# Reordering of ScalarE and VectorE work in the plain feed-forward tiles, and of the first-product copy in the tile pairs

A Trainium2 kernel in raw Bass, reviewed for correctness before it was run.

## The reference

~~~python
import jax, jax.numpy as jnp
from jax import lax
import numpy as np
import math
D_MODEL = 1024
BATCH = 1
SEQ = 512
DEPTH = 1
D_MIX = D_MODEL
D_A = D_MIX // 2
D_B = D_MIX - D_A
CHUNK = 128
H_A = 4
HD_A = D_A // H_A
H_B = 4
HD_B = D_B // H_B
CONV_W = 31
D_FF = 4 * D_MODEL
IN_COLS = 2 * D_A + 2 * D_B
EPS = 1e-6
def rms_norm(x, g):
    xf = x.astype(jnp.float32)
    y = xf * lax.rsqrt(jnp.mean(xf * xf, axis=-1, keepdims=True) + EPS)
    return (y * g.astype(jnp.float32)).astype(x.dtype)
def layer_norm(x, g, b):
    xf = x.astype(jnp.float32)
    mu = jnp.mean(xf, axis=-1, keepdims=True)
    var = jnp.mean(jnp.square(xf - mu), axis=-1, keepdims=True)
    y = (xf - mu) * lax.rsqrt(var + EPS)
    return (y * g.astype(jnp.float32) + b.astype(jnp.float32)).astype(x.dtype)
def spatial_gating(u_a, v_a, ln_g, ln_b, w_s, b_s):
    bsz, seq, _ = u_a.shape
    u = jax.nn.gelu(u_a, approximate=False)
    v = layer_norm(jax.nn.gelu(v_a, approximate=False), ln_g, ln_b)
    v = v.reshape(bsz, seq // CHUNK, CHUNK, H_A, HD_A)
    mask = jnp.tril(jnp.ones((CHUNK, CHUNK), dtype=w_s.dtype))
    w = w_s * mask[None]
    mixed = jnp.einsum('hts,bcshd->bcthd', w, v)
    mixed = mixed + jnp.transpose(b_s)[None, None, :, :, None]
    return u * mixed.reshape(bsz, seq, D_A)
def conformer_conv(val_b, gate_b, conv_w, conv_b, ln_g, ln_b):
    bsz, seq, _ = val_b.shape
    g = val_b * jax.nn.sigmoid(gate_b)
    c = lax.conv_general_dilated(
        g, conv_w[:, None, :].astype(g.dtype),
        window_strides=(1,), padding=[(CONV_W - 1, 0)],
        dimension_numbers=('NWC', 'WIO', 'NWC'),
        feature_group_count=D_B)
    c = c + conv_b
    c = layer_norm(c.reshape(bsz, seq, H_B, HD_B),
                   ln_g.reshape(H_B, HD_B), ln_b.reshape(H_B, HD_B))
    return jax.nn.silu(c).reshape(bsz, seq, D_B)
def first_inputs(seed: int = 0) -> dict:
    key = jax.random.key(seed)
    ks = jax.random.split(key, 20)
    f32 = jnp.float32
    nrm = lambda k, shape, scale: jax.random.normal(k, shape, f32) * scale
    return {
        "x": jax.random.normal(ks[0], (BATCH, SEQ, D_MODEL), f32),
        "norm1_g": 1.0 + nrm(ks[1], (DEPTH, D_MODEL), 0.05),
        "w_in": nrm(ks[2], (DEPTH, D_MODEL, IN_COLS), D_MODEL ** -0.5),
        "sgu_ln_g": 1.0 + nrm(ks[3], (DEPTH, D_A), 0.05),
        "sgu_ln_b": nrm(ks[4], (DEPTH, D_A), 0.02),
        "sgu_w": nrm(ks[5], (DEPTH, H_A, CHUNK, CHUNK), CHUNK ** -0.5),
        "sgu_b": 1.0 + nrm(ks[6], (DEPTH, H_A, CHUNK), 0.1),
        "conv_w": nrm(ks[7], (DEPTH, CONV_W, D_B), CONV_W ** -0.5),
        "conv_b": nrm(ks[8], (DEPTH, D_B), 0.02),
        "conv_ln_g": 1.0 + nrm(ks[9], (DEPTH, D_B), 0.05),
        "conv_ln_b": nrm(ks[10], (DEPTH, D_B), 0.02),
        "w_out": nrm(ks[11], (DEPTH, D_MIX, D_MODEL), D_MIX ** -0.5),
        "norm2_g": 1.0 + nrm(ks[12], (DEPTH, D_MODEL), 0.05),
        "w_ff1": nrm(ks[13], (DEPTH, D_MODEL, D_FF), D_MODEL ** -0.5),
        "w_ff2": nrm(ks[14], (DEPTH, D_FF, D_MODEL), D_FF ** -0.5),
        "final_g": 1.0 + nrm(ks[15], (D_MODEL,), 0.05),
    }
def first_block(x, norm1_g, w_in, sgu_ln_g, sgu_ln_b, sgu_w, sgu_b, conv_w, conv_b,
              conv_ln_g, conv_ln_b, w_out, norm2_g, w_ff1, w_ff2, final_g):
    for l in range(DEPTH):
        h = rms_norm(x, norm1_g[l])
        proj = jnp.einsum('bsd,dc->bsc', h, w_in[l])
        u_a = proj[..., :D_A]
        v_a = proj[..., D_A:2 * D_A]
        val_b = proj[..., 2 * D_A:2 * D_A + D_B]
        gate_b = proj[..., 2 * D_A + D_B:]
        a_out = spatial_gating(u_a, v_a, sgu_ln_g[l], sgu_ln_b[l], sgu_w[l], sgu_b[l])
        b_out = conformer_conv(val_b, gate_b, conv_w[l], conv_b[l],
                               conv_ln_g[l], conv_ln_b[l])
        mix = jnp.concatenate([a_out, b_out], axis=-1)
        x = x + jnp.einsum('bsc,cd->bsd', mix, w_out[l])
        h = rms_norm(x, norm2_g[l])
        f = jnp.square(jax.nn.relu(jnp.einsum('bsd,df->bsf', h, w_ff1[l])))
        x = x + jnp.einsum('bsf,fd->bsd', f, w_ff2[l])
    return rms_norm(x, final_g)
HEAD_DIM = 64
DSA_HEADS = 8
DIFF_HEADS = 4
DIFF_DIM = 64
IDX_HEADS = 8
IDX_DIM = 64
TOPK_MAX = 256
D_FF_2 = 4 * D_MODEL
ROPE_THETA = 10000.0
Q_BLOCK = 128
NEG = -1e30
DSA_W = DSA_HEADS * HEAD_DIM
DIFF_W = DIFF_HEADS * 2 * DIFF_DIM
MIX_W = DSA_W + DIFF_W
IN_SIZES = (DSA_W, DSA_W, DSA_W,
            IDX_HEADS * IDX_DIM, IDX_DIM, IDX_HEADS,
            DIFF_W, DIFF_W, DIFF_W)
IN_COLS_2 = int(sum(IN_SIZES))
SPLIT_POINTS = tuple(int(v) for v in np.cumsum(IN_SIZES)[:-1])
f32 = jnp.float32
def rmsnorm(x, g):
    xf = x.astype(f32)
    y = xf * lax.rsqrt(jnp.mean(xf * xf, axis=-1, keepdims=True) + EPS)
    return (y * g.astype(f32)).astype(x.dtype)
def rope_tables(seq, dim):
    inv = 1.0 / (ROPE_THETA ** (jnp.arange(0, dim, 2, dtype=f32) / dim))
    ang = jnp.arange(seq, dtype=f32)[:, None] * inv[None, :]
    return jnp.cos(ang), jnp.sin(ang)
def apply_rope(x, cos, sin):
    xf = x.astype(f32)
    x1, x2 = jnp.split(xf, 2, axis=-1)
    c = cos[None, :, None, :]
    s = sin[None, :, None, :]
    return jnp.concatenate([x1 * c - x2 * s, x2 * c + x1 * s], axis=-1).astype(x.dtype)
def dsa_attention(q, k, v, q_idx, k_idx, w_idx):
    B, S, H, Dh = q.shape
    topk = min(TOPK_MAX, S // 4)
    n_blocks = S // Q_BLOCK
    key_pos = jnp.arange(S)
    k_idx_f = k_idx.astype(f32)
    idx_scale = (IDX_HEADS ** -0.5) * (IDX_DIM ** -0.5)
    def block(i):
        start = i * Q_BLOCK
        qpos = start + jnp.arange(Q_BLOCK)
        qi = lax.dynamic_slice_in_dim(q_idx, start, Q_BLOCK, axis=1).astype(f32)
        wi = lax.dynamic_slice_in_dim(w_idx, start, Q_BLOCK, axis=1).astype(f32)
        logits = jnp.einsum('bqhd,bsd->bqhs', qi, k_idx_f)
        score = jnp.einsum('bqhs,bqh->bqs', jax.nn.relu(logits), wi) * idx_scale
        causal = key_pos[None, :] <= qpos[:, None]
        score = jnp.where(causal[None], score, -jnp.inf)
        _, sel = lax.top_k(score, topk)
        valid = sel <= qpos[None, :, None]
        k_sel = jax.vmap(lambda a, ib: a[ib])(k, sel).astype(f32)
        v_sel = jax.vmap(lambda a, ib: a[ib])(v, sel).astype(f32)
        qb = lax.dynamic_slice_in_dim(q, start, Q_BLOCK, axis=1).astype(f32)
        s = jnp.einsum('bqhd,bqkhd->bhqk', qb, k_sel) * (Dh ** -0.5)
        s = jnp.where(valid[:, None], s, NEG)
        p = jax.nn.softmax(s, axis=-1)
        o = jnp.einsum('bhqk,bqkhd->bqhd', p, v_sel)
        return o.astype(q.dtype)
    out = lax.map(block, jnp.arange(n_blocks))
    return out.transpose(1, 0, 2, 3, 4).reshape(B, S, H, Dh)
def diff_attention(q1, q2, k1, k2, v, lam):
    B, S, H, Dd = q1.shape
    n_blocks = S // Q_BLOCK
    key_pos = jnp.arange(S)
    k1f, k2f, vf = k1.astype(f32), k2.astype(f32), v.astype(f32)
    def block(i):
        start = i * Q_BLOCK
        qpos = start + jnp.arange(Q_BLOCK)
        causal = (key_pos[None, :] <= qpos[:, None])[None, None]
        def probs(qh, kf):
            qb = lax.dynamic_slice_in_dim(qh, start, Q_BLOCK, axis=1).astype(f32)
            s = jnp.einsum('bqhd,bshd->bhqs', qb, kf) * (Dd ** -0.5)
            return jax.nn.softmax(jnp.where(causal, s, NEG), axis=-1)
        p = probs(q1, k1f) - lam * probs(q2, k2f)
        o = jnp.einsum('bhqs,bshe->bqhe', p, vf)
        return o.astype(v.dtype)
    out = lax.map(block, jnp.arange(n_blocks))
    return out.transpose(1, 0, 2, 3, 4).reshape(B, S, H, 2 * Dd)
def second_inputs(seed: int = 0) -> dict:
    key = jax.random.key(seed)
    ks = jax.random.split(key, 16)
    nrm = jax.random.normal
    x = nrm(ks[0], (BATCH, SEQ, D_MODEL), f32)
    w_in = nrm(ks[1], (DEPTH, D_MODEL, IN_COLS_2), f32) * D_MODEL ** -0.5
    w_out = nrm(ks[2], (DEPTH, MIX_W, D_MODEL), f32) * MIX_W ** -0.5
    w_up = nrm(ks[3], (DEPTH, D_MODEL, D_FF_2), f32) * D_MODEL ** -0.5
    w_down = nrm(ks[4], (DEPTH, D_FF_2, D_MODEL), f32) * D_FF_2 ** -0.5
    g_pre_mix = 1.0 + 0.02 * nrm(ks[5], (DEPTH, D_MODEL), f32)
    g_post_mix = 1.0 + 0.02 * nrm(ks[6], (DEPTH, D_MODEL), f32)
    g_pre_mlp = 1.0 + 0.02 * nrm(ks[7], (DEPTH, D_MODEL), f32)
    g_post_mlp = 1.0 + 0.02 * nrm(ks[8], (DEPTH, D_MODEL), f32)
    g_diff_sub = 1.0 + 0.02 * nrm(ks[9], (DEPTH, 2 * DIFF_DIM), f32)
    lambda_q1 = 0.1 * nrm(ks[10], (DEPTH, DIFF_DIM), f32)
    lambda_k1 = 0.1 * nrm(ks[11], (DEPTH, DIFF_DIM), f32)
    lambda_q2 = 0.1 * nrm(ks[12], (DEPTH, DIFF_DIM), f32)
    lambda_k2 = 0.1 * nrm(ks[13], (DEPTH, DIFF_DIM), f32)
    return {"x": x, "w_in": w_in, "w_out": w_out, "w_up": w_up, "w_down": w_down,
            "g_pre_mix": g_pre_mix, "g_post_mix": g_post_mix,
            "g_pre_mlp": g_pre_mlp, "g_post_mlp": g_post_mlp,
            "g_diff_sub": g_diff_sub,
            "lambda_q1": lambda_q1, "lambda_k1": lambda_k1,
            "lambda_q2": lambda_q2, "lambda_k2": lambda_k2}
def second_block(x, w_in, w_out, w_up, w_down, g_pre_mix, g_post_mix, g_pre_mlp,
              g_post_mlp, g_diff_sub, lambda_q1, lambda_k1, lambda_q2, lambda_k2):
    B, S, _ = x.shape
    cos, sin = rope_tables(S, HEAD_DIM)
    for layer in range(DEPTH):
        h = rmsnorm(x, g_pre_mix[layer])
        proj = jnp.einsum('bsd,dc->bsc', h, w_in[layer])
        (q_a, k_a, v_a, q_i, k_i, w_i, q_d, k_d, v_d) = jnp.split(proj, SPLIT_POINTS, axis=-1)
        q_a = apply_rope(q_a.reshape(B, S, DSA_HEADS, HEAD_DIM), cos, sin)
        k_a = apply_rope(k_a.reshape(B, S, DSA_HEADS, HEAD_DIM), cos, sin)
        v_a = v_a.reshape(B, S, DSA_HEADS, HEAD_DIM)
        q_i = apply_rope(q_i.reshape(B, S, IDX_HEADS, IDX_DIM), cos, sin)
        k_i = apply_rope(k_i.reshape(B, S, 1, IDX_DIM), cos, sin)[:, :, 0]
        o_a = dsa_attention(q_a, k_a, v_a, q_i, k_i, w_i)
        q_d = q_d.reshape(B, S, DIFF_HEADS, 2, DIFF_DIM)
        k_d = k_d.reshape(B, S, DIFF_HEADS, 2, DIFF_DIM)
        v_d = v_d.reshape(B, S, DIFF_HEADS, 2 * DIFF_DIM)
        q1 = apply_rope(q_d[:, :, :, 0], cos, sin)
        q2 = apply_rope(q_d[:, :, :, 1], cos, sin)
        k1 = apply_rope(k_d[:, :, :, 0], cos, sin)
        k2 = apply_rope(k_d[:, :, :, 1], cos, sin)
        lam_init = 0.8 - 0.6 * math.exp(-0.3 * layer)
        lam = (jnp.exp(jnp.sum(lambda_q1[layer].astype(f32) * lambda_k1[layer].astype(f32)))
               - jnp.exp(jnp.sum(lambda_q2[layer].astype(f32) * lambda_k2[layer].astype(f32)))
               + lam_init)
        o_d = diff_attention(q1, q2, k1, k2, v_d, lam)
        o_d = (rmsnorm(o_d, g_diff_sub[layer]).astype(f32) * (1.0 - lam_init)).astype(x.dtype)
        mix = jnp.concatenate([o_a.reshape(B, S, DSA_W), o_d.reshape(B, S, DIFF_W)], axis=-1)
        y = jnp.einsum('bsc,cd->bsd', mix, w_out[layer])
        x = x + rmsnorm(y, g_post_mix[layer])
        h = rmsnorm(x, g_pre_mlp[layer])
        u = jax.nn.relu(jnp.einsum('bsd,df->bsf', h, w_up[layer]))
        y = jnp.einsum('bsf,fd->bsd', u * u, w_down[layer])
        x = x + rmsnorm(y, g_post_mlp[layer])
    return x
def setup_inputs(seed=0):
    out = dict(first_inputs(seed))
    for name, value in second_inputs(seed + 1).items():
        if name != "x":
            out[name + "_2"] = value
    return out
def reference(
    x, norm1_g, w_in, sgu_ln_g, sgu_ln_b, sgu_w, sgu_b, conv_w, conv_b, conv_ln_g, conv_ln_b,
    w_out, norm2_g, w_ff1, w_ff2, final_g, w_in_2, w_out_2, w_up_2, w_down_2, g_pre_mix_2,
    g_post_mix_2, g_pre_mlp_2, g_post_mlp_2, g_diff_sub_2, lambda_q1_2, lambda_k1_2,
    lambda_q2_2, lambda_k2_2,
):
    x = first_block(
        x, norm1_g, w_in, sgu_ln_g, sgu_ln_b, sgu_w, sgu_b, conv_w, conv_b, conv_ln_g,
        conv_ln_b, w_out, norm2_g, w_ff1, w_ff2, final_g,
    )
    return second_block(
        x, w_in_2, w_out_2, w_up_2, w_down_2, g_pre_mix_2, g_post_mix_2, g_pre_mlp_2,
        g_post_mlp_2, g_diff_sub_2, lambda_q1_2, lambda_k1_2, lambda_q2_2, lambda_k2_2,
    )
_drawn_inputs = setup_inputs
def setup_inputs(seed=0):
    import zlib
    import numpy as np
    out = dict(_drawn_inputs(seed))
    spreads = {}
    factors = {'sgu_ln_g': 9.54,
     'sgu_ln_b': 23.607,
     'conv_ln_b': 3.391,
     'g_post_mix_2': 3.989,
     'g_pre_mlp_2': 12.617,
     'g_post_mlp_2': 45.136,
     'g_diff_sub_2': 12.129,
     'lambda_q1_2': 43.528,
     'lambda_k1_2': 200.0,
     'lambda_q2_2': 2.781,
     'sgu_b': 3.059}
    for name, (base, spread) in spreads.items():
        noise = np.random.default_rng([zlib.crc32(name.encode()), seed]).standard_normal(out[name].shape)
        drawn = base * np.exp(spread * noise) if base else spread * noise
        out[name] = __import__('jax').numpy.asarray(drawn.astype(out[name].dtype))
    for name, factor in factors.items():
        out[name] = (out[name] * factor).astype(out[name].dtype)
    return out
~~~

## The kernel before

This version passed the check below.

Parts that the change does not touch are left out, as marked.

~~~python
from contextlib import ExitStack
import math
import numpy as np
import concourse.bass as bass
from concourse import mybir
F32 = mybir.dt.float32
F32R = mybir.dt.float32r
ALU = mybir.AluOpType
ACT = mybir.ActivationFunctionType
P = 128
D = 1024
S = 512
KT = D // P
TB = S // P
FF = 4 * D
FT = FF // P
FH = FT // 2
TAPS = 31
PAD = TAPS - 1
POOL_TAPS = 10
HEADS = 8
HD = 64
TOPK = 128
DIFF_HEADS = 4
EPS = 1e-6
NEG = -1e30
TAKEN = -3e38
LAM_INIT = 0.8 - 0.6 * math.exp(0.0)
IDX_SCALE = (8 ** -0.5) * (64 ** -0.5)
ATT_SCALE = 64 ** -0.5
SLOTS = 4
WARM_MIDDLE = 3
Q = S // 2
EARLY = slice(0, Q)
LATE = slice(Q, S)
PLAIN = 8
C_GLU = 0
C_V = C_GLU + 8
C_U = C_V + 4
C_OUT1 = C_U + 4
C_FF1 = C_OUT1 + 8
C_IDXK = C_FF1 + 4 * FH
C_QI = C_IDXK + 1
C_QD = C_QI + 4
C_KD = C_QD + 4
C_VD = C_KD + 4
C_VA = C_VD + 4
C_QK = C_VA + 4
C_OUT2 = C_QK + 8
C_FF2 = C_OUT2 + 8
CHUNKS = C_FF2 + 4 * FH
# ... lines 52 to 54 left out
E_VD = E_P2 + 13
E_VA = E_VD + 4
E_QK = E_VA + 4
E_OUT2 = E_QK + 8
E_FF2 = E_OUT2 + 16
TURNED_NORMS = (0, 5, 13)
DIFF_TILES = DIFF_HEADS * TB
PAIRS = HEADS // 2
TILES = DIFF_TILES + PAIRS * TB
SPREAD_AT = {14: 0, 15: 1, 19: 2, 20: 3}
HIGH_AT = {16: 0, 17: 1, 19: 2, 20: 3}
LOW_AT = {20: 2, 21: 3}
X3_FROM = 22
PIECES = {19: 1, 20: 1, 21: 2, 24: 2, 27: 2, 30: 2, 31: 2, 32: 2}
OUT2_BANKS = (0, 6, 2, 3)
X1_BANKS = (4, 5, 6, 3)
QK_BANKS = (0, 1, 2, 0, 1, 2, 0, 2)
QK_EVICTED = (0, 0, 0, 1, 2, 3, 4, 6)
MOVES_AFTER = {C_QK + 10: 6, C_QK + 12: 7, C_QK + 13: 8, C_QK + 15: 9}
# ... lines 74 to 88 left out
LATER = slice(P, S)
# ... lines 90 to 98 left out
COLS = {}
# ... lines 100 to 105 left out
NCOLS = _at
ROW_BS, ROW_LAM = 0, S
NROWS = S + 4 * HD
PAIR_RUNS = ((C_FF1 + PLAIN, PLAIN, FH // 2 - PLAIN // 2), (C_FF1 + 2 * FH, FH, FH // 2),
             (C_FF2 + PLAIN, 2 * FH + PLAIN, FH // 2 - PLAIN // 2))
def pairs_of(run):
    first = sum(count for _, _, count in PAIR_RUNS[:run])
    return range(first, first + PAIR_RUNS[run][2])
def run_of(p):
    return next(run for run in range(len(PAIR_RUNS)) if p in pairs_of(run))
def place_in(p):
# ... lines 117 to 127 left out
def build(nc, a):
    ctx = ExitStack()
    with ctx:
# ... lines 131 to 139 left out
        def sem(name):
            return ctx.enter_context(nc.semaphore(name))
# ... lines 142 to 240 left out
        bank = [ctx.enter_context(nc.psum_tensor(f"bank{i}", [P, S], F32)) for i in range(8)]
        NB = bank[7]
# ... lines 243 to 306 left out
        def product_bank(p, i):
            return bank[(7 * place_in(p) + i) % 5][:, EARLY]
        def col(name, k, n=1):
            return cols[:, COLS[name] + k:COLS[name] + k + n]
        block = ctx.enter_context(nc.Block())
        @block.sync
        def _(sp):
# ... lines 314 to 343 left out
            def load_range(first, last):
# ... lines 345 to 348 left out
                for n in range(last // SLOTS * SLOTS, last):
                    load(n)
            def load_behind_pairs(run):
                first, last = chunk_of(pairs_of(run)[0]), chunk_of(pairs_of(run)[-1]) + 2
                for n in range(first + SLOTS, last + SLOTS):
                    sp.wait_ge(sum_made, 4 * (pairs_of(run)[0] + (n - SLOTS - first) // 2 + 1))
                    load(n)
            load_range(SLOTS, C_FF1 + PLAIN + SLOTS)
# ... lines 357 to 381 left out
        def _(pool):
# ... lines 383 to 466 left out
            def x4_squares():
                done = 5 * KT
                pool.wait_ge(sq_ready, done + 2)
                nc.gpsimd.tensor_tensor(ss[:], sq[0][:], sq[1][:], ALU.add).then_inc(sq_added, 2)
                for k in range(2, KT):
                    pool.wait_ge(sq_ready, done + k + 1)
                    pool.wait_ge(sq_added, done + k)
                    nc.gpsimd.tensor_tensor(ss[:], ss[:], sq[k % 2][:], ALU.add).then_inc(sq_added, 1)
            after_chunk = {C_GLU + 7: (lambda: glu(1),), C_V + 1: (lambda: glu(2),), C_U: (lambda: glu(3),),
                           C_U + 2: (lambda: head_low(0),), C_U + 3: (lambda: conv_taps(2),),
# ... lines 477 to 485 left out
            def split_pair(p):
# ... lines 487 to 505 left out
                nc.gpsimd.tensor_tensor(low_b[:, 0:512], b[:, 512:], high_b[:, 0:512].bitcast(F32), ALU.subtract
                                        ).then_inc(split_ready, 1)
            def split_pairs(run):
                for p in pairs_of(run):
                    split_pair(p)
                n0, f0 = chunk_of(p) + 2, tile_pair(p) + 2
                for c in range(SLOTS):
# ... lines 513 to 516 left out
                    else:
                        pool.wait_ge(chunk_done, n0)
                        pool.wait_ge(ul_ready, f0)
                    high(n % SLOTS)
                    pool.wait_ge(high_ready, n + 1)
# ... lines 522 to 553 left out
        def _(pe):
# ... lines 555 to 646 left out
            def norm_sums_last(i, count):
                pe.wait_ge(bc_used, i)
                mm(NB[:], ident[:], eps[:, 0:1].to_broadcast([P, S]), start=True, stop=False)
                mean = inv[:, 0:1].to_broadcast([P, P])
                pe.wait_ge(sq_added, count - 1)
                for t in range(TB):
                    mm(NB[:, t * P:t * P + P], ss[:, t * P:t * P + P], mean, start=False, stop=False)
# ... lines 654 to 797 left out
            def pair(p):
# ... lines 799 to 816 left out
                if alone and run != 1:
                    pe.wait_ge(t_ready, 32 if run else 16)
                pe.wait_ge(sum_ready, 4 * p + 1)
                if alone:
# ... lines 821 to 843 left out
            def spread_kept():
                pe.wait_ge(sum_ready, 4 * len(pairs_of(0)))
                norm_spread(5)
            def feed_forward(h, c0):
# ... lines 848 to 881 left out
            def logits(i0):
                for i in range(i0, i0 + 4):
                    tb, h = 1 + i // HEADS, i % HEADS
                    N = (tb + 1) * P
# ... lines 886 to 982 left out
            def out2_piece(piece):
# ... lines 984 to 995 left out
                if k == 3:
                    last.then_inc(chunk_done if o % 2 else even_out_done, 1)
            def project_part(c, k0, k1):
                out, slot = bank[QK_BANKS[c]], (C_QK + c) % SLOTS
                if k0 == 0:
# ... lines 1001 to 1116 left out
        def _(act):
            A = nc.scalar.activation
# ... lines 1119 to 1122 left out
            def norm_sd(i):
                if i in TURNED_NORMS:
                    act.wait_ge(totals_ready, TURNED_NORMS.index(i) + 1)
                    A(sd[:, 0:TB], totals[:], ACT.Sqrt, scale=1.0 / D, bias=eps[:, 0:1]).then_inc(sd_ready, 1)
                    return
                act.wait_ge(sums_done, i + 1)
# ... lines 1129 to 1132 left out
            def norm_rb(i, out):
                act.wait_ge(bc_done, i + 1)
                A(out[:], NB[:], ACT.Copy).then_inc(bc_used, 1)
            squares = [0]
            def square(src, scale=1.0):
                i = squares[0]
                if i >= 2:
                    act.wait_ge(sq_added, i - 1)
                A(sq[i % 2][:], src, ACT.Square, scale=scale).then_inc(sq_ready, 1)
                squares[0] += 1
            act.wait_ge(gain1_loaded, 16)
            act.wait_ge(consts_ready, 11)
            for k in range(KT):
                act.wait_ge(x_loaded[k], 16)
                A(xh[:, k], x[:, k], ACT.Copy, scale=col("norm1", k)).then_inc(xh_ready, 1)
                if k >= 2:
                    act.wait_ge(xl_ready, k - 1)
                A(xg_bank[k % 2][:], x[:, k], ACT.Copy, scale=col("norm1", k)).then_inc(xg_ready, 1)
            for k in range(KT):
                if k >= 2:
                    act.wait_ge(sq_added, k - 1)
                A(sq_bank[k % 2][:], x[:, k], ACT.Square).then_inc(sq_ready, 1)
            squares[0] += KT
# ... lines 1156 to 1163 left out
            def head_in(h):
                act.wait_ge(centered, h + 1)
                if h >= 2:
                    act.wait_ge(bc_used, h)
                    act.wait_ge(sums_done, h)
                A(sq[h % 2][:], bank[4][:], ACT.Square).then_inc(head_sq, 1)
                A(cm[:, h % 2], bank[4][:], ACT.Copy).then_inc(cm_ready, 1)
            def head_out(h):
                act.wait_ge(bc_used, h + 2)
# ... lines 1173 to 1179 left out
                act.wait_ge(silu_ready, h + 1)
                A(uh[:, 4 + h], out[:], ACT.Copy).then_inc(mixb_high, 1)
            def u_gelu(j):
                act.wait_ge(evacuated, E_U + j + 1)
                A(ug[:, j], tmp[j % 2][:], ACT.Gelu).then_inc(u_ready, 1)
            def v_gelu(t):
                if t < 3:
                    act.wait_ge(natural_done, t + 1)
                else:
                    act.wait_ge(chunk_done, C_V + 4)
                A(vg[:, t], bank[t][:], ACT.Gelu, scale=rn1[:, t:t + 1]).then_inc(evacuated, 1)
            def a_high(h):
                act.wait_ge(mix_used, h + 1)
                A(uh[:, h], bank[h][:], ACT.Copy).then_inc(mixa_high, 1)
            for j in range(4):
                sigmoid(j)
# ... lines 1196 to 1203 left out
            for t in range(TB):
                A(vg[:, t], vg[:, t], ACT.Identity, scale=mvs[:, t, 3:4], bias=mvs[:, t, 4:5]).then_inc(v_normed, 1)
            for h in range(4):
                u_gelu(h)
                if h:
                    a_high(h - 1)
            a_high(3)
            head_in(1)
            norm_sd(2)
            head_out(1)
            A(soft[:, 0:1], eps[:, 0:1], ACT.Sqrt).then_inc(table_loaded, 1)
            head_in(2)
            norm_sd(3)
            head_out(2)
            A(soft[:, 0:1], eps[:, 0:1], ACT.Sqrt).then_inc(table_loaded, 1)
            head_in(3)
            norm_sd(4)
            head_out(3)
            A(soft[:, 0:1], eps[:, 0:1], ACT.Sqrt).then_inc(table_loaded, 1)
            for k in range(KT):
                act.wait_ge(x1_ready, k + 1)
                A(xh[:, k], x1_bank[k % 4][:], ACT.Copy, scale=col("norm2", k)).then_inc(xh_ready, 1)
                A(x[:, k], x1_bank[k % 4][:], ACT.Copy).then_inc(x1_kept, 1)
                act.wait_ge(x1_kept, k + 1)
                square(x[:, k])
            def scaled_parts(k, gain):
                act.wait_ge(t_ready, 4 * k)
                A(bank[4][:, EARLY], x[:, k % 4, EARLY], ACT.Copy, scale=col(gain, k % 4)).then_inc(scaled_part, 1)
                A(bank[5][:, EARLY], x[:, 4 + k % 4, LATE], ACT.Copy, scale=col(gain, 4 + k % 4)
                  ).then_inc(scaled_part, 1)
            def t_round(k):
                act.wait_ge(t_made, 4 * k + 4)
                for t, src in enumerate((bank[4][:, EARLY], bank[4][:, LATE], bank[5][:, EARLY], bank[5][:, LATE])):
                    A(t_high[t][:, k % 4], src, ACT.Copy).then_inc(t_rounded, 1)
            def sum_round(p, i):
                role, part, made = ((1, 1, 2), (1, 0, 1), (2, 0, 4), (2, 1, 3))[i]
                act.wait_ge(sum_made, 4 * p + made)
                if place_in(p) == 0:
                    act.wait_ge(chunk_done, chunk_of(p) - 3 + role)
                else:
                    act.wait_ge(product_done, 6 * (p - 1) + 3 + i)
                A(wh[slot_of(p, role)][:, 512 * part:512 * part + 512], bank[7 - made % 2][:], ACT.Copy
                  ).then_inc(sum_rounded, 1)
            def keep_product(p):
                act.wait_ge(product_done, 6 * p + 1)
                if place_in(p):
                    act.wait_ge(part_added, 5 * p - 3)
                A(first_product(p), product_bank(p, 0), ACT.Copy).then_inc(product_kept, 1)
            def raise_tile(p, i):
                f = tile_pair(p) + i
                act.wait_ge(evacuated, evacuations(f) + 1)
                A(pair_buffer(p, i), pair_buffer(p, i), ACT.Relu).then_inc(raised, 1)
                act.wait_ge(raised, 2 * p + i + 1)
                A(uh[:, f % FH], pair_buffer(p, i), ACT.Square).then_inc(uh_ready, 1)
            def square_tile(p, i):
                f = tile_pair(p) + i
                act.wait_ge(ul_ready, f)
                A(bank[square_bank(p)][:], pair_buffer(p, i), ACT.Square).then_inc(square_ready, 1)
            def plain_tiles(first, norm, k0, p, gain):
                for c in range(PLAIN):
                    act.wait_ge(evacuated, evacuations(first + c) + 1)
                    A(uh[:, c], sq[c % 2][:], ACT.Square).then_inc(uh_ready, 1)
                    A(sq[c % 2][:], sq[c % 2][:], ACT.Square).then_inc(square_ready, 1)
                    if c < 3:
                        t_round(k0 + c + 1)
                    if c < 2:
                        scaled_parts(k0 + c + 2, gain)
                    if c == 4:
                        norm_sd(norm)
                    if c >= PLAIN - 2:
                        for i in range(2):
                            sum_round(p, 2 * (c - PLAIN + 2) + i)
            def pair_tiles(run):
                for p in pairs_of(run):
                    keep_product(p)
                    if place_in(p):
                        square_tile(p - 1, 1)
                    if p < pairs_of(run)[-1]:
                        for i in range(4):
                            sum_round(p + 1, i)
                    raise_tile(p, 0)
                    square_tile(p, 0)
                    raise_tile(p, 1)
                square_tile(p, 1)
            act.wait_ge(xl_ready, KT + 6)
            scaled_parts(0, "norm2")
            t_round(0)
            scaled_parts(1, "norm2")
            plain_tiles(0, 5, 0, pairs_of(0)[0], "norm2")
            pair_tiles(0)
            norm_rb(5, rb)
            for i in range(4):
                sum_round(pairs_of(1)[0], i)
            act.wait_ge(down_out, 8)
            pair_tiles(1)
            act.wait_ge(chunk_done, C_FF1 + 3 * FH)
            act.dma_start(cosr[:], a["cos"]).then_inc(tables_loaded, 16)
            act.dma_start(sinr[:], a["sin"]).then_inc(tables_loaded, 16)
            act.wait_ge(gain_ready, 1)
            for k in range(KT):
                act.wait_ge(down_out, 8 + k + 1)
                A(xh[:, k], x[:, k], ACT.Copy, scale=fgp[:, k:k + 1]).then_inc(xh_ready, 1)
                square(x[:, k])
                square(x[:, k], scale=col("final", k))
            norm_sd(6)
            act.wait_ge(second_mean, 1)
            A(sd[:, 4:8], rn[:, 4:8], ACT.Sqrt, bias=eps[:, 0:1]).then_inc(sd_ready, 1)
            act.wait_ge(lam_dots, 2)
            A(nlam[:, 2:4], nlam[:, 0:2], ACT.Exp).then_inc(lam_exp, 1)
            act.wait_ge(tables_scaled, 2)
            norm_rb(6, rb)
            norm_rb(7, rb2)
# ... lines 1316 to 1327 left out
            act.wait_ge(wi_transposed, 1)
            A(wnat[:, 1:].rearrange("p a b -> p (a b)"), bank[6][:, 32:P], ACT.Copy).then_inc(wnat_ready, 1)
            move_rope(0, qi, 0)
            move_rope(1, qi, 1)
            def relu(i0):
                for i in range(i0, i0 + 4):
                    N = (2 + i // HEADS) * P
# ... lines 1335 to 1337 left out
                    else:
                        act.wait_ge(sq_added, 4 * KT)
                    A(relus[i % 4][:, 0:N], bank[4 + i % 4][:, 0:N], ACT.Relu).then_inc(relu_out, 1)
            def natural(dst, n0, before):
                for t in range(TB):
                    if t < 3:
                        act.wait_ge(natural_done, before + t + 1)
                    else:
                        act.wait_ge(chunk_done, n0 + 4)
                    A(dst[:, t], bank[(1 + t) % 4][:], ACT.Copy, scale=rn1[:, t:t + 1]).then_inc(evacuated, 1)
            relu(0)
            move_rope(2, qd, 0)
# ... lines 1350 to 1359 left out
            def exp(n):
                diff, h, tb = tile_of(n)
                N = (tb + 1) * P
# ... lines 1363 to 1368 left out
            def keep_turned(n):
                diff, h, tb = tile_of(n)
                N = (tb + 1) * P
# ... lines 1372 to 1377 left out
                for e in turns_of(n):
                    act.wait_ge(turned, turns_to(n - 1) + e + 1)
                    A(pT[n % 2][e][:, 0:N], bank[turn_bank[e]][:, 0:N], ACT.Copy).then_inc(pT_ready, 1)
            def keep_output(h):
                act.wait_ge(pv_done, 4 * (h + 1))
# ... lines 1383 to 1385 left out
                if h >= 2:
                    act.wait_ge(sums_done, 6 + h)
                A(kept[h][:], bank[1 if h == 3 else 6][:], ACT.Copy).then_inc(o_kept, 1)
                act.wait_ge(o_kept, h + 1)
                A(sq[h % 2][:], kept[h][:], ACT.Square).then_inc(head_sq, 1)
            def head_roots(n):
                act.wait_ge(sums_done, n // 8 * 2 + 7)
                A(sd[:, 0:8], NB[:, 0:8], ACT.Sqrt).then_inc(sd_ready, 1)
            def step(n):
# ... lines 1395 to 1398 left out
                if n in HIGH_AT:
                    h = HIGH_AT[n]
                    act.wait_ge(chunk_done, C_OUT2)
                    act.wait_ge(bc_used, 9 + h)
                    A(xh[:, 4 + h], kept[h][:] if h < 2 else NB[:], ACT.Copy).then_inc(xh_ready, 1)
                ends_head = n % 4 == 0 and 1 <= n // 4 <= DIFF_HEADS
                if n == DIFF_TILES:
# ... lines 1406 to 1408 left out
                for piece in pieces_at(n):
                    o, k = divmod(piece, 4)
                    if k == 3:
                        if o % 2:
                            act.wait_ge(chunk_done, C_OUT2 + o // 2 + 1)
                        else:
                            act.wait_ge(even_out_done, o // 2 + 1)
                        A(ym[:, o], bank[(2, 7)[o % 2]][:], ACT.Copy).then_inc(evacuated, 1)
                if ends_head and n < DIFF_TILES:
                    keep_output(n // 4 - 1)
# ... lines 1419 to 1422 left out
                if n > DIFF_TILES + TB and n % TB == 1 or n == TILES:
                    pair = (n - DIFF_TILES - 1) // TB - (n != TILES)
                    act.wait_ge(pv_done, DIFF_TILES + TB * (pair + 1))
                    A(xh[:, pair], bank[(6, 1)[pair % 2]][:], ACT.Copy).then_inc(xh_ready, 1)
            for n in range(-2, TILES + 1):
                step(n)
            A(soft[:, 0:1], eps[:, 0:1], ACT.Sqrt).then_inc(table_loaded, 1)
            for k in range(KT):
                act.wait_ge(evacuated, E_OUT2 + 8 + k + 1)
                if k == 0:
                    act.wait_ge(sums_done, 11)
                square(ym[:, k])
                if k == KT - 1:
                    norm_sd_last(12)
                A(ym[:, k], ym[:, k], ACT.Copy, scale=col("post_mix", k)).then_inc(ym_gained, 1)
            def keep_x4(k):
                act.wait_ge(xl_ready, 4 * KT + k + 1)
                A(x[:, k], x4_bank[k % 3][:], ACT.Copy).then_inc(x4_kept, 1)
            for k in range(KT):
                act.wait_ge(x4_ready, k + 1)
                A(xh[:, k], x4_bank[k % 3][:], ACT.Copy, scale=col("pre_mlp", k)).then_inc(xh_ready, 1)
                if k:
                    keep_x4(k - 1)
                    act.wait_ge(x4_kept, k)
                    square(x[:, k - 1])
            keep_x4(KT - 1)
            act.wait_ge(x4_kept, KT)
            square(x[:, KT - 1])
            act.wait_ge(xl_ready, 5 * KT)
            scaled_parts(4, "pre_mlp")
            t_round(4)
            scaled_parts(5, "pre_mlp")
            plain_tiles(2 * FH, 13, 4, pairs_of(2)[0], "pre_mlp")
            pair_tiles(2)
            act.wait_ge(chunk_done, C_FF2 + FH)
            act.dma_start(post[:], a["post"].partition_broadcast(P)).then_inc(post_loaded, 16)
            with act.Fori(0, FH // 4) as r:
                for c in range(4):
                    act.wait_ge(evacuated, r * 4 + (E_FF2 + FH + c + 1))
                    act.wait_ge(ul_ready, r * 4 + (3 * FH + c - 3))
                    A(tmb[c][:], tmp[c][:], ACT.Square).then_inc(square_ready, 1)
                    A(uh[:, bass.ds(r * 4 + c, 1), :].rearrange("p a n -> p (a n)"), tmp[c][:], ACT.Square
                      ).then_inc(uh_ready, 1)
            def move_x4(b, c):
                act.dma_start(x4r[32 * c:32 * c + 32, :, :, b], x4b[32 * b:32 * b + 32, c]
                              ).then_inc(x4_moved, 16)
            act.wait_ge(x4_turned, KT)
            for i in range(16):
                act.wait_ge(chunk_done, C_FF2 + 3 * FH + i // 3 + 1)
                move_x4(i // 4, i % 4)
            act.wait_ge(row_scaled, 1)
            for t in range(TB):
                act.wait_ge(down_out, 16 + TB + t + 1)
                A(tmp[t][:], y0[:, t], ACT.Square, scale=row_scale[:, t:t + 1], accum_out=row_squares[:, t:t + 1]).then_inc(first_squares, 1)
            def last_rows(t):
                act.wait_ge(rows_done, 6 + t + 1)
# ... lines 1479 to 1485 left out
            def first_rows(t):
                act.wait_ge(last_factor, t + 1)
                act.wait_ge(first_gained, t + 1)
                A(y0[:, t], y0[:, t], ACT.Copy, scale=row_factor[:, t:t + 1]).then_inc(first_scaled, 1)
            last_rows(0)
            for t in range(1, TB):
# ... lines 1492 to 1494 left out
        def _(dve):
            V = nc.vector
# ... lines 1497 to 1505 left out
            def add_square(acc, first, out=None):
                i = squares[0]
                dve.wait_ge(sq_ready, i + 1)
                if first:
                    V.tensor_copy(acc[:], sq[i % 2][:]).then_inc(sq_added, 1)
                else:
                    dve.wait_ge(sq_added, i)
                    V.tensor_tensor((acc if out is None else out)[:], acc[:], sq[i % 2][:], ALU.add).then_inc(sq_added, 1)
                squares[0] += 1
            def low_part(k, src, gain):
                dve.wait_ge(xh_ready, lows[0] + 1)
                V.scalar_tensor_tensor(out=xl[:, k], in0=src, scalar=gain, in1=xh[:, k].bitcast(F32),
# ... lines 1518 to 1523 left out
            def lam_products():
# ... lines 1525 to 1528 left out
                dve.wait_ge(lam_dots, 2)
            def norm_total(i):
                dve.wait_ge(sums_done, i + 1 if i < 7 else i)
                V.reduce_sum(totals[:], NB[:].rearrange("p (a b) -> p a b", a=TB), mybir.AxisListType.X
                             ).then_inc(totals_ready, 1)
            def norm_factor(i, keep=None):
                dve.wait_ge(sd_ready, i + 1 if i < 8 else i - 1)
                if i:
# ... lines 1537 to 1547 left out
            for k in range(KT):
                dve.wait_ge(sq_ready, k + 1)
                if k == 0:
                    V.tensor_copy(ss[:], sq_bank[0][:]).then_inc(sq_added, 1)
                else:
                    dve.wait_ge(sq_added, k)
                    V.tensor_tensor(ss[:], sq_bank[k % 2][:], ss[:], ALU.add).then_inc(sq_added, 1)
            squares[0] += KT
            dve.wait_ge(cols_loaded, 16)
# ... lines 1557 to 1569 left out
            DVE_TAPS = [(j, t) for j in range(4) for t in range(POOL_TAPS if j == 3 else 0, TAPS)]
# ... lines 1571 to 1749 left out
            def x1_square(k):
                i = squares[0]
                dve.wait_ge(sq_ready, i + 1)
                if k == 0:
                    V.tensor_copy(NB[:], sq[i % 2][:]).then_inc(sq_added, 1)
                else:
                    dve.wait_ge(sq_added, i)
                    V.tensor_tensor(NB[:] if k < KT - 1 else ss[:], sq[i % 2][:], NB[:], ALU.add).then_inc(sq_added, 1)
                squares[0] += 1
            out1_last(0)
            out1_last(1)
            for k in range(KT):
# ... lines 1762 to 1764 left out
                x1_square(k)
            def t_sums(k, part, gain):
                first, second = x[:, k % 4], x[:, 4 + k % 4]
                g1, g2 = col(gain, k % 4), col(gain, 4 + k % 4)
                t1, t2, t3, t4 = bank[4][:, EARLY], bank[4][:, LATE], bank[5][:, EARLY], bank[5][:, LATE]
                def scaled_less(out, src, gain, other):
                    V.scalar_tensor_tensor(out=out, in0=src, scalar=gain, in1=other, op0=ALU.mult, op1=ALU.subtract
                                           ).then_inc(t_made, 1)
                def t_rest(t, src, rounded):
                    dve.wait_ge(t_rounded, 4 * k + rounded)
                    V.tensor_tensor(t_low[t][:, k % 4], src, t_high[t][:, k % 4].bitcast(F32), ALU.subtract
                                    ).then_inc(t_ready, 1)
                if part == 0:
                    dve.wait_ge(scaled_part, 2 * k + 2)
                    scaled_less(t1, first[:, LATE], g1, t1)
                    scaled_less(t3, first[:, LATE], g1, t3)
# ... lines 1781 to 1789 left out
            def raws(p):
                n = chunk_of(p)
                return raw[n % SLOTS], raw[(n + 1) % SLOTS]
            def weight_sums_first(p):
                ra, rbw = raws(p)
                n = chunk_of(p)
# ... lines 1796 to 1801 left out
                V.tensor_tensor(bank[7][:], bank[6][:], ra[:, 0:512], ALU.subtract).then_inc(sum_made, 1)
            def weight_sums_last(p):
                ra, rbw = raws(p)
                dve.wait_ge(sum_ready, 4 * p + 2)
                V.tensor_tensor(bank[6][:], ra[:, 512:], bank[7][:], ALU.subtract).then_inc(sum_made, 1)
                V.tensor_tensor(bank[7][:], bank[7][:], rbw[:, 512:], ALU.subtract).then_inc(sum_made, 1)
            def weight_rest(p, i):
                role, part, made = ((1, 1, 2), (1, 0, 1), (2, 0, 4), (2, 1, 3))[i]
                slot, at = slot_of(p, role), slice(512 * part, 512 * part + 512)
# ... lines 1811 to 1827 left out
            def seventh_product(p):
                dve.wait_ge(product_done, 6 * p + 5)
                V.tensor_tensor(pair_buffer(p, 1)[:, EARLY], product_bank(p, 4), second_sum(p), ALU.add
                                ).then_inc(part_added, 1)
                dve.wait_ge(part_added, 5 * p + 3)
                V.tensor_tensor(pair_buffer(p, 1)[:, LATE], product_bank(p, 4), pair_buffer(p, 0)[:, LATE], ALU.add
                                ).then_inc(part_added, 1)
            def third_product(p):
                dve.wait_ge(product_done, 6 * p + 6)
                dve.wait_ge(part_added, 5 * p + 5)
                out = pair_buffer(p, 0)[:, LATE]
                V.tensor_tensor(out, product_bank(p, 5), out, ALU.add).then_inc(evacuated, 1)
            def fourth_product(p):
                dve.wait_ge(chunk_done, chunk_of(p) + 2)
                dve.wait_ge(part_added, 5 * p + 4)
                out = pair_buffer(p, 1)[:, EARLY]
                V.tensor_tensor(out, product_bank(p, 6), out, ALU.add).then_inc(evacuated, 1)
            def rest_of_tile(f, src):
                dve.wait_ge(square_ready, f + 1)
                V.tensor_tensor(ul[:, f % FH], src, uh[:, f % FH].bitcast(F32), ALU.subtract).then_inc(ul_ready, 1)
            def scaled_down(k, n0, done0):
                dve.wait_ge(chunk_done, n0 + 2 * k + 2)
                link(mul(bank[4 + k % 2][:], bank[4 + k % 2][:], rb[:]))
                V.tensor_tensor(x[:, k], bank[4 + k % 2][:], x[:, k], ALU.add).then_inc(down_out, 1)
            def plain_run(c0, norm, k0, p, gain):
                t_sums(k0, 0, gain)
                t_sums(k0, 1, gain)
                for c in range(PLAIN):
                    f = PAIR_RUNS[run_of(p)][1] - PLAIN + c
                    dve.wait_ge(chunk_done, c0 + c + 1)
                    V.tensor_scalar(sq[c % 2][:], bank[c % 4][:], 0.0, None, ALU.max).then_inc(evacuated, 1)
                    if c < 3:
                        t_sums(k0 + c + 1, 0, gain)
                    if c == PLAIN - 1:
                        weight_sums_last(p)
                    rest_of_tile(f, sq[c % 2][:])
                    if c < 3:
                        t_sums(k0 + c + 1, 1, gain)
                    if c == 4:
                        norm_total(norm)
                    if c == 5:
                        norm_factor(norm)
                    if c == PLAIN - 2:
                        weight_sums_first(p)
                    if c >= PLAIN - 2:
                        for i in range(2):
                            weight_rest(p, 2 * (c - PLAIN + 2) + i)
            def pair_run(run):
                pairs = pairs_of(run)
                for p in pairs:
                    following = p < pairs[-1]
                    first_corner(p)
                    if following:
                        weight_sums_first(p + 1)
                    second_product(p)
                    if place_in(p):
                        rest_of_tile(tile_pair(p - 1) + 1, bank[square_bank(p - 1)][:])
                    fifth_product(p)
                    if following:
                        weight_rest(p + 1, 0)
                        weight_rest(p + 1, 1)
                    seventh_product(p)
                    if following:
                        weight_sums_last(p + 1)
                    third_product(p)
                    if following:
                        weight_rest(p + 1, 2)
                    fourth_product(p)
                    if following:
                        weight_rest(p + 1, 3)
                    rest_of_tile(tile_pair(p), bank[square_bank(p)][:])
                rest_of_tile(tile_pair(p) + 1, bank[square_bank(p)][:])
# ... lines 1900 to 1914 left out
            link(V.tensor_scalar(diff_gain[:], col("diff_g", 0), 1.0 - LAM_INIT, None, ALU.mult))
            mul(fgp[:], col("final", 0, 8), col("pre_mix", 0, 8)).then_inc(gain_ready, 1)
            dve.wait_ge(gain_ready, 1)
            for k in range(KT):
# ... lines 1919 to 1979 left out
            def index_scores(i0):
                for i in range(i0, i0 + 4):
                    tb, h = 1 + i // HEADS, i % HEADS
                    N = (tb + 1) * P
# ... lines 1984 to 1997 left out
            def top_max():
                for q in range(3):
                    N = (q + 2) * P
# ... lines 2001 to 2003 left out
            def top_replace():
                for q in range(3):
                    N = (q + 2) * P
# ... lines 2007 to 2010 left out
            def top_mask():
                dve.wait_ge(top_step, marks[0])
                for tb in range(1, TB):
                    N = (tb + 1) * P
# ... lines 2015 to 2040 left out
            def shift(n):
                diff, h, tb = tile_of(n)
                N = (tb + 1) * P
# ... lines 2044 to 2052 left out
            def normalise(n):
                diff, h, tb = tile_of(n)
                N = (tb + 1) * P
# ... lines 2056 to 2145 left out
                if k >= 3:
                    dve.wait_ge(x4_kept, k - 2)
                dve.wait_ge(ym_gained, k + 1)
                mul(x4_bank[k % 3][:], ym[:, k], NB[:]).then_inc(y_scaled if k < KT - 1 else bc_used, 1)
            def x4_sum(k):
                dve.wait_ge(x3_ready, k + 1)
                out = x4_bank[k % 3][:]
                if k < KT - 1:
                    dve.wait_ge(y_scaled, k + 1)
                else:
                    dve.wait_ge(bc_used, 13)
                V.tensor_tensor(out, out, x[:, k], ALU.add).then_inc(x4_ready, 1)
            def x4_low(k):
                low_part(k, x4_bank[k % 3][:], col("pre_mlp", k))
            x4_scale(0)
            x4_sum(0)
            x4_scale(1)
            for k in range(KT):
                x4_low(k)
                if k < KT - 1:
                    x4_sum(k + 1)
                if k < KT - 2:
                    x4_scale(k + 2)
            squares[0] += KT
            dve.wait_ge(sq_added, 6 * KT)
            plain_run(C_FF2, 13, 4, pairs_of(2)[0], "pre_mlp")
            dve.wait_ge(rn_ready, 14)
            link(mul(row_scale[:], rn[:, 0:TB], rn[:, 0:TB]))
            link(mul(row_weight[:], row_scale[:], row_scale[:]))
            link(V.reciprocal(row_weight[:], row_weight[:]))
            V.tensor_scalar(row_weight_mean[:], row_weight[:], 1.0 / D, None, ALU.mult).then_inc(row_scaled, 1)
            pair_run(2)
            def rows_out(n0, done0, t):
                if t < 3:
                    dve.wait_ge(rows_done, done0 + t + 1)
                else:
                    dve.wait_ge(chunk_done, n0 + 8)
            for t in range(TB):
                rows_out(C_FF2 + FH, 0, t)
                V.tensor_copy(y0[:, t], bank[4 + t][:]).then_inc(down_out, 1)
            with dve.Fori(0, FH // 4) as r:
                for c in range(4):
                    dve.wait_ge(chunk_done, r * 4 + (C_FF2 + 2 * FH + c + 1))
                    dve.wait_ge(uh_ready, r * 4 + (3 * FH + c - 3))
                    V.tensor_scalar(tmp[c][:], bank[4 + c][:], 0.0, None, ALU.max).then_inc(evacuated, 1)
                    dve.wait_ge(uh_ready, r * 4 + (3 * FH + c + 1))
                    V.tensor_tensor(ul[:, bass.ds(r * 4 + c, 1), :].rearrange("p a n -> p (a n)"), tmb[c][:],
                                    uh[:, bass.ds(r * 4 + c, 1), :].rearrange("p a n -> p (a n)").bitcast(F32),
                                    ALU.subtract).then_inc(ul_ready, 1)
# ... lines 2195 to 2219 left out
def kernel(**inputs):
# ... lines 2221 to 2263 left out
    arrays = {
# ... lines 2265 to 2270 left out
        "cos": np.tile(np.cos(angle), (4, 1)),
        "sin": np.tile(np.sin(angle), (4, 1)),
# ... lines 2273 to 2276 left out
    a = {n: nc.dram_tensor(n, v.shape, mybir.dt.from_np(v.dtype), kind="ExternalInput").ap()
         for n, v in arrays.items()}
    a["out"] = nc.dram_tensor("out", (TB, P, D), F32, kind="ExternalOutput").ap()
# ... lines 2280 to 2283 left out
~~~

## The change

The change tightens the ScalarE/VectorE pipeline around the eight plain feed-forward tiles that precede a run of seven-product pairs. Each plain tile is evacuated before the rests of the same round of activation sums, and bank 4 is refilled as soon as its own two rests are taken. The weight sums of the first pair start at tile 5 instead of tile 6, so its operands are ready sooner. In the pair runs, ScalarE copies the next pair's first product out of PSUM before it raises and squares the current pair's tiles.

~~~diff
--- before.py
+++ after.py
@@ -1226,10 +1226,12 @@
                 A(x[:, k], x1_bank[k % 4][:], ACT.Copy).then_inc(x1_kept, 1)
                 act.wait_ge(x1_kept, k + 1)
                 square(x[:, k])
             def scaled_parts(k, gain):
+                if k:
+                    act.wait_ge(t_ready, 4 * k - 2)
+                A(bank[4][:, EARLY], x[:, k % 4, EARLY], ACT.Copy, scale=col(gain, k % 4)).then_inc(scaled_part, 1)
                 act.wait_ge(t_ready, 4 * k)
-                A(bank[4][:, EARLY], x[:, k % 4, EARLY], ACT.Copy, scale=col(gain, k % 4)).then_inc(scaled_part, 1)
                 A(bank[5][:, EARLY], x[:, 4 + k % 4, LATE], ACT.Copy, scale=col(gain, 4 + k % 4)
                   ).then_inc(scaled_part, 1)
             def t_round(k):
                 act.wait_ge(t_made, 4 * k + 4)
@@ -1260,36 +1262,37 @@
                 act.wait_ge(ul_ready, f)
                 A(bank[square_bank(p)][:], pair_buffer(p, i), ACT.Square).then_inc(square_ready, 1)
             def plain_tiles(first, norm, k0, p, gain):
                 for c in range(PLAIN):
+                    if c < 4:
+                        t_round(k0 + c)
                     act.wait_ge(evacuated, evacuations(first + c) + 1)
                     A(uh[:, c], sq[c % 2][:], ACT.Square).then_inc(uh_ready, 1)
                     A(sq[c % 2][:], sq[c % 2][:], ACT.Square).then_inc(square_ready, 1)
                     if c < 3:
-                        t_round(k0 + c + 1)
-                    if c < 2:
-                        scaled_parts(k0 + c + 2, gain)
-                    if c == 4:
+                        scaled_parts(k0 + c + 1, gain)
+                    if c == PLAIN - 3:
                         norm_sd(norm)
-                    if c >= PLAIN - 2:
-                        for i in range(2):
-                            sum_round(p, 2 * (c - PLAIN + 2) + i)
+                        sum_round(p, 0)
+                        sum_round(p, 1)
+                    if c == PLAIN - 2:
+                        sum_round(p, 2)
+                        sum_round(p, 3)
             def pair_tiles(run):
+                keep_product(pairs_of(run)[0])
                 for p in pairs_of(run):
-                    keep_product(p)
                     if place_in(p):
                         square_tile(p - 1, 1)
                     if p < pairs_of(run)[-1]:
                         for i in range(4):
                             sum_round(p + 1, i)
+                        keep_product(p + 1)
                     raise_tile(p, 0)
                     square_tile(p, 0)
                     raise_tile(p, 1)
                 square_tile(p, 1)
             act.wait_ge(xl_ready, KT + 6)
             scaled_parts(0, "norm2")
-            t_round(0)
-            scaled_parts(1, "norm2")
             plain_tiles(0, 5, 0, pairs_of(0)[0], "norm2")
             pair_tiles(0)
             norm_rb(5, rb)
             for i in range(4):
@@ -1449,10 +1452,8 @@
             act.wait_ge(x4_kept, KT)
             square(x[:, KT - 1])
             act.wait_ge(xl_ready, 5 * KT)
             scaled_parts(4, "pre_mlp")
-            t_round(4)
-            scaled_parts(5, "pre_mlp")
             plain_tiles(2 * FH, 13, 4, pairs_of(2)[0], "pre_mlp")
             pair_tiles(2)
             act.wait_ge(chunk_done, C_FF2 + FH)
             act.dma_start(post[:], a["post"].partition_broadcast(P)).then_inc(post_loaded, 16)
@@ -1849,30 +1850,39 @@
                 dve.wait_ge(chunk_done, n0 + 2 * k + 2)
                 link(mul(bank[4 + k % 2][:], bank[4 + k % 2][:], rb[:]))
                 V.tensor_tensor(x[:, k], bank[4 + k % 2][:], x[:, k], ALU.add).then_inc(down_out, 1)
             def plain_run(c0, norm, k0, p, gain):
-                t_sums(k0, 0, gain)
-                t_sums(k0, 1, gain)
-                for c in range(PLAIN):
-                    f = PAIR_RUNS[run_of(p)][1] - PLAIN + c
+                f0 = PAIR_RUNS[run_of(p)][1] - PLAIN
+                def evacuate(c):
                     dve.wait_ge(chunk_done, c0 + c + 1)
                     V.tensor_scalar(sq[c % 2][:], bank[c % 4][:], 0.0, None, ALU.max).then_inc(evacuated, 1)
+                def rest(c):
+                    rest_of_tile(f0 + c, sq[c % 2][:])
+                for c in range(4):
+                    t_sums(k0 + c, 0, gain)
+                    if c == 0:
+                        dve.wait_ge(sq_added, (6 if norm == 13 else 2) * KT)
+                    evacuate(c)
+                    t_sums(k0 + c, 1, gain)
                     if c < 3:
-                        t_sums(k0 + c + 1, 0, gain)
-                    if c == PLAIN - 1:
-                        weight_sums_last(p)
-                    rest_of_tile(f, sq[c % 2][:])
-                    if c < 3:
-                        t_sums(k0 + c + 1, 1, gain)
-                    if c == 4:
-                        norm_total(norm)
-                    if c == 5:
-                        norm_factor(norm)
-                    if c == PLAIN - 2:
-                        weight_sums_first(p)
-                    if c >= PLAIN - 2:
-                        for i in range(2):
-                            weight_rest(p, 2 * (c - PLAIN + 2) + i)
+                        rest(c)
+                evacuate(4)
+                rest(3)
+                evacuate(5)
+                rest(4)
+                norm_total(norm)
+                weight_sums_first(p)
+                rest(5)
+                weight_rest(p, 0)
+                weight_rest(p, 1)
+                norm_factor(norm)
+                evacuate(6)
+                weight_sums_last(p)
+                rest(6)
+                weight_rest(p, 2)
+                weight_rest(p, 3)
+                evacuate(7)
+                rest(7)
             def pair_run(run):
                 pairs = pairs_of(run)
                 for p in pairs:
                     following = p < pairs[-1]
@@ -2166,9 +2176,8 @@
                     x4_sum(k + 1)
                 if k < KT - 2:
                     x4_scale(k + 2)
             squares[0] += KT
-            dve.wait_ge(sq_added, 6 * KT)
             plain_run(C_FF2, 13, 4, pairs_of(2)[0], "pre_mlp")
             dve.wait_ge(rn_ready, 14)
             link(mul(row_scale[:], rn[:, 0:TB], rn[:, 0:TB]))
             link(mul(row_weight[:], row_scale[:], row_scale[:]))
~~~

## The check

The check is the build for the chip, then a run in the instruction-level simulator with its race detector on. The run must end, and the outputs must be finite and agree with the reference within bounds. The ways it can end:

A. it passes
B. a data race: two accesses to the same memory (SBUF, PSUM or DRAM) that nothing orders, a PSUM bank conflict among them
C. a semaphore race: a wait that different increments can meet, or an increment or clear that is not ordered with a wait and can change what the wait sees
D. deadlock or hang: instructions wait on each other for ever, whether the build finds the cycle, the simulator stops, or the run times out
E. NaN or inf turns up in an output or on the way
F. wrong values: finite, but they differ from the reference by more than the check allows
G. a read of memory that was never written or still holds another tile's data, or an access out of bounds
H. the build refuses the kernel: no space, an operand or instruction that the hardware rules do not allow, or a check of the builder such as low-precision accumulation
I. the chip stops the program with an error

## The review, before the run

**Early refill of bank 4.** `scaled_parts(k)` now writes `bank[4][:, EARLY]` after `t_ready >= 4k-2`, which is two rests into round k-1. This is safe only if those two rests are t1 and t2, both in bank 4. Were t3 second, ScalarE would write bank 4 while VectorE read its LATE half. The order of the `t_rest` calls is not shown. `t_round` rounds t1, t2, t3, t4, and `t_rest` takes a separate `rounded` argument, which suggests grouping by bank. Bank 5 still waits for `4k`. VectorE waits for `scaled_part >= 2k+2`, so it sees both halves.

**sq[0] and sq[1].** VectorE now runs evacuate(4), rest(3), evacuate(5), rest(4).
- Evacuate(4) overwrites sq[0] after rest(2), which waited for `square_ready` of tile 2, so ScalarE has finished there.
- Evacuate(5) follows rest(3), evacuate(6) follows rest(4), and evacuate(7) follows rest(5).
- Rest(3) then evacuate(5) is a same-engine read followed by a write. `weight_sums_last` already does this on bank 7 without a wait.

**sq_added.** The counts are 8 after norm 0, 16 after x1, 32 after x2, 40 after ym and 48 after x4, where the pool adds 2+6. So `2*KT` and `6*KT` are both reached. Only `t_sums(4, 0)` moves ahead of the wait, and it touches only x, the gain columns and banks 4 and 5.

**Trip through a plain run.**
- ScalarE does t_round(c) before it waits for evacuate(c). VectorE does t_sums(c,0), evacuate(c), t_sums(c,1), rest(c). No cycle for c = 0..3.
- At c = 5, `norm_sd` needs `norm_total`, which needs rest(4), already squared.
- `sum_round(p,0)` and `(p,1)` need `sum_made` 4p+2 and `chunk_done` c0+6. Both precede any VectorE wait on their results.
- Rest(5) needs the squares issued before `norm_sd`. `norm_factor` needs `sd_ready`, already issued.
- At c = 6, rounds 2 and 3 need chunk_done c0+7, the same count that evacuate(6) waits for. `weight_sums_last` comes before rest(6), so there is no cycle.

**Bank 7.** `norm_total` reads NB before `weight_sums_first` overwrites it, on one engine. The later factor uses `totals` and `sd` in SBUF.

**Weight slots.** Roles 1 and 2 reuse the slots of tiles 5 and 6. The unchanged `chunk_of(p) - 3 + role` gives exactly c0+6 and c0+7.

**Pair run.** `keep_product` still runs once per pair.
- Its `part_added >= 5p-3` was implied by `raise_tile(p-1,1)`, which now comes after it. It equals 5(p-1)+2. Seventh, third and fourth products wait for 5p+3, 5p+5 and 5p+4, so first corner and second product should be increments 1 and 2, the readers of the kept product. That fits a dedicated buffer, although `first_product` is not shown.
- Product bank (p+1,0) equals (p,2) modulo 5, distinct from the banks of the third and fourth products.
- For deadlock, ScalarE now needs TensorE's first product of p+1 before raising p. TensorE needs `sum_ready` 4(p+1)+1 only after that product, and its `sum_round` precedes the new wait. VectorE reaches that rest before it waits for tile p's squares.

**Least trusted place.** TensorE's entry to the first pair is unchanged. Its visible `sum_ready >= 4p+1` used to imply evacuate(6); now it implies only evacuate(5). Products 2 and 3 go to banks 2 and 3, last read by evacuate(6) and evacuate(7). Even before the change, `sum_ready` 4p+2 did not cover evacuate(7). An explicit `evacuated` wait must therefore exist, probably in the hidden `if alone:` body. If it covers all plain tiles, bank 2 is safe too. If it guards bank 3 only, product 2 races evacuate(6).

**Numerics.** Operands and formulas are unchanged, and no new buffer is read before it is written.

Chances: A 72%, B 16%, C 1%, D 6%, E 1%, F 2%, G 1%, H 1%, I 0%.

Forecast: A.

## The result

The version failed with a data race.

~~~text
RaceCondition: Single-core race (core 0)
WRITE(sq1_76) without proper synchronization with prior op READ(sq1_76) which is DVE instruction #267, but this WRITE is only synchronized with DVE instructions through #261.
Prior Instruction I-9580 : DVE TensorTensor wait:S[square_ready]>=4 out=[dt.float32r@ul_65_set+1536:[[8192, 128], [1, 512]]] in=[dt.float32@sq1_76_set:[[512, 128], [1, 512]], dt.float32@uh_64_set+1536:[[8192, 128], [1, 512]]] op=AluOpType.subtract  update:S[ul_ready]++1
Current Instruction I-9582 : DVE TensorScalarPtr wait:S[chunk_done]>=30 out=[dt.float32@sq1_76_set:[[512, 128], [1, 512]]] in=[dt.float32@bank1_set:[[512, 128], [1, 512]], 0] op0=AluOpType.max reverse0=False op1=AluOpType.bypass reverse1=False apply_transpose=False is_tensor_scalar_addr=False is_scalar_tensor_tensor=False is_tensor_tensor_scan=False negate_second_output=False  update:S[evacuated]++1
~~~

## The repair

A later version passed the same check. Against the failing version:

~~~diff
--- before.py
+++ after.py
@@ -1848,18 +1848,20 @@
                 V.tensor_tensor(ul[:, f % FH], src, uh[:, f % FH].bitcast(F32), ALU.subtract).then_inc(ul_ready, 1)
             def scaled_down(k, n0, done0):
                 dve.wait_ge(chunk_done, n0 + 2 * k + 2)
                 link(mul(bank[4 + k % 2][:], bank[4 + k % 2][:], rb[:]))
                 V.tensor_tensor(x[:, k], bank[4 + k % 2][:], x[:, k], ALU.add).then_inc(down_out, 1)
             def plain_run(c0, norm, k0, p, gain):
                 f0 = PAIR_RUNS[run_of(p)][1] - PLAIN
                 def evacuate(c):
                     dve.wait_ge(chunk_done, c0 + c + 1)
+                    if c >= 4:
+                        dve.wait_ge(ul_ready, f0 + c - 1)
                     V.tensor_scalar(sq[c % 2][:], bank[c % 4][:], 0.0, None, ALU.max).then_inc(evacuated, 1)
                 def rest(c):
                     rest_of_tile(f0 + c, sq[c % 2][:])
                 for c in range(4):
                     t_sums(k0 + c, 0, gain)
                     if c == 0:
                         dve.wait_ge(sq_added, (6 if norm == 13 else 2) * KT)
                     evacuate(c)
                     t_sums(k0 + c, 1, gain)
~~~

## Why

**The fault.** `plain_run` alternates two buffers, `sq[c % 2]`. `evacuate(c)` writes one; `rest(c)`, through `rest_of_tile`, reads it. Nothing but program order on VectorE now separates the last read of `sq[1]` for tile 3 from its overwrite for tile 5:

`rest(3)`
`evacuate(5)`

**Matching the message.** From the constants, `C_FF1` is 8 + 4 + 4 + 8 = 24. `evacuate(5)` of the first plain run therefore waits for `chunk_done` 24 + 5 + 1 = 30, reads `bank[5 % 4]`, which is bank1, and writes `sq[1]`. That is I-9582. In that run f0 is 0, so `rest(3)` waits for `square_ready` 4 and writes `ul` at element 3 * 512 = 1536. That is I-9580.

**What VectorE had observed.** The wait in `rest(3)` is met by ScalarE, whose squares of tile 3 waited for `evacuated` of tile 3. It therefore proves VectorE complete only through `evacuate(3)`. Part 1 of the fourth `t_sums` round and `evacuate(4)` come after that, then `rest(3)` itself. If part 1 of `t_sums` is four instructions, as four `t_ready` steps per round suggest, those six run from #262 to #267, and `evacuate(3)` is #261. The body of part 1 is left out, so this count is an inference. The `chunk_done` wait adds nothing later, as the message says.

**Why the older order passed.** There the order was `rest(3)`, `evacuate(4)`, `rest(4)`, `evacuate(5)`. The wait of `rest(4)` for `square_ready` 5 passes through ScalarE's wait on `evacuate(4)`, and that instruction follows `rest(3)`. The round trip through ScalarE ordered the read without a wait of its own. Moving `evacuate(5)` ahead of `rest(4)` removed it.

**Other trips.**
- `evacuate(2)` and `evacuate(3)` still follow a rest that supplies the round trip.
- `evacuate(4)` is covered if part 1 of the fourth `t_sums` round waits on `t_rounded`: `t_round` waits for `t_made` from `t_sums(k0 + 3, 0)`, which follows `rest(2)`.
- `evacuate(6)` is covered by `norm_factor`: its `sd_ready` comes from `norm_sd`, which waits for `norm_total`, issued after `rest(4)`.
- `evacuate(7)` is covered by `rest(6)`, whose wait passes through `evacuate(6)`, issued after `rest(5)`.

The uncovered trip is c = 5. The second plain run has the same order, but the check stopped before any result for it.

**The repair.** The whole repair is two lines:

`if c >= 4:`
`dve.wait_ge(ul_ready, f0 + c - 1)`

The buffer of `evacuate(c)` was last read by `rest(c - 2)`, whose increment takes `ul_ready` to f0 + c - 1. For c = 5 that is 4, the completion of I-9580. This is real ordering on the reader's completion, not suppression of the check. By the trace above, c = 4, 6 and 7 appear to have been covered already. The wait cannot deadlock, because the awaited rest stands earlier in VectorE's own order. The earlier `scaled_parts` refill, the moved `keep_product`, the earlier weight sums and the moved `sq_added` wait all remain in the version that passed.

**Not settled.** `weight_sums_last` reads bank 7 and then writes it in the next instruction with no wait shown between them, and it passed. That second instruction also reads bank 7 in place. Why the checker accepts that pair and refuses this one is not shown.

## On a chip

Nothing shown settles whether this would corrupt data on a chip; the checker certainly objects. The Trainium skill's page "VectorE: DVE Perf Modes" measures a stale same-engine read after a write with no semaphore, and says the pipeline flush after each op is not a data-visibility fence. It reports no measurement for a write that follows a read, so harm here is possible but unproven.

## The review in hindsight

The review stopped at the exact pair that failed: "Rest(3) then evacuate(5) is a same-engine read followed by a write. `weight_sums_last` already does this on bank 7 without a wait." It assumed that VectorE's program order is enough and closed the point by precedent.

The precedent differs in form, though nothing shown says that this is why the checker accepts it. The second instruction of `weight_sums_last` reads bank 7 as well as writing it, whereas `evacuate(5)` reads bank1 and only writes `sq[1]`.

The printed code was enough to find the lost ordering. Asking which completed VectorE instruction `square_ready >= 4` proves leads back to `evacuate(3)`, which precedes `rest(3)`. Comparing with the old loop shows that `rest(4)` used to stand before `evacuate(5)` and supplied the round trip.

The line "evacuate(6) follows rest(4), and evacuate(7) follows rest(5)" has the same gap in argument. Those trips are saved by other waits that the review did not cite there.

The 16% given to B appears to rest mainly on TensorE's entry to the first pair. The repair does not touch that place, and the repaired version passed.

## What to carry to other kernels

When instructions on one engine are reordered, list every buffer overwrite and find the wait that proves the last reader complete. Program order on that engine did not satisfy the race detector here. A wait met by another engine proves completion of the waiting engine's own instructions at most up to the latest of them that the other engine had waited for, directly or through others, so moving a write ahead of such a wait can remove an ordering that no line states. Before relying on a precedent that passed, compare the form of its reads and writes, the memory they are in and the waits around them.
